# A change to a kernel

A Trainium2 kernel in raw Bass. Each change is traced through the code before it is run; then its result is given, and at the end why.

## The inputs

From the reference program:

~~~python
D_MODEL = 2048
BATCH = 1
SEQ = 512
DEPTH = 1
GRID_W = 64
CTX_LEN = 256
N_HEADS = 16
QK_NOPE = 128
QK_ROPE = 64
V_DIM = 128
Q_LORA = 512
KV_LORA = 512
ROPE_THETA = 10000.0
N_FOURIER_GROUPS = 4
FOURIER_GROUP_DIM = 256
FOURIER_DIM = N_FOURIER_GROUPS * FOURIER_GROUP_DIM
KV_END = KV_LORA + QK_ROPE
IN_SPLITS = (KV_LORA, KV_END, KV_END + Q_LORA, KV_END + Q_LORA + FOURIER_DIM,
             KV_END + Q_LORA + FOURIER_DIM + D_MODEL)
IN_DIM = KV_END + Q_LORA + FOURIER_DIM + 2 * D_MODEL
PEER_HEADS = 8
N_KEYS = 128
N_EXPERTS = N_KEYS * N_KEYS
PEER_KEY_DIM = 256
PEER_HALF = PEER_KEY_DIM // 2
PEER_TOPK = 16
Q_BLOCK = 128
TOKEN_BLOCK = 128
DEEPNORM_ALPHA = (2.0 * DEPTH) ** 0.25
DEEPNORM_BETA = (8.0 * DEPTH) ** -0.25
EPS = 1e-6
kernel_name = 'hybrid_mla_fnet_peer_dit_block'
_drawn_inputs = setup_inputs
def setup_inputs(seed: int = 0) -> dict:
    key = jax.random.key(seed)
    ks = jax.random.split(key, 24)
    L, D = DEPTH, D_MODEL
    def nrm(k, shape, s):
        return jax.random.normal(k, shape, jnp.float32) * s
    return {
        'x': nrm(ks[0], (BATCH, SEQ, D), 1.0),
        'c': nrm(ks[1], (BATCH, D), 1.0),
        'ctx': nrm(ks[2], (BATCH, CTX_LEN, D), 1.0),
        'c_ctx': nrm(ks[3], (D,), 1.0),
        'w_mod': nrm(ks[4], (L, D, 6 * D), 0.5 * D ** -0.5),
        'b_mod': nrm(ks[5], (L, 6 * D), 0.01),
        'w_in': nrm(ks[6], (L, D, IN_DIM), D ** -0.5),
        'b_in': nrm(ks[7], (L, IN_DIM), 0.01),
        'q_norm_g': 1.0 + nrm(ks[8], (L, Q_LORA), 0.01),
        'w_uq': nrm(ks[9], (L, Q_LORA, N_HEADS * (QK_NOPE + QK_ROPE)), Q_LORA ** -0.5),
        'kv_norm_g': 1.0 + nrm(ks[10], (L, KV_LORA), 0.01),
        'w_ukv': nrm(ks[11], (L, KV_LORA, N_HEADS * (QK_NOPE + V_DIM)), KV_LORA ** -0.5),
        'w_o_mla': nrm(ks[12], (L, N_HEADS * V_DIM, D), (N_HEADS * V_DIM) ** -0.5),
        'w_fourier': nrm(ks[13], (L, FOURIER_DIM, D), FOURIER_DIM ** -0.5),
        'w_out': nrm(ks[14], (L, D, D), DEEPNORM_BETA * D ** -0.5),
        'ln1_g': 1.0 + nrm(ks[15], (L, D), 0.01),
        'ln1_b': nrm(ks[16], (L, D), 0.01),
        'peer_wq': nrm(ks[17], (L, D, PEER_HEADS * PEER_KEY_DIM), D ** -0.5),
        'peer_keys': nrm(ks[18], (L, PEER_HEADS, 2, N_KEYS, PEER_HALF), PEER_HALF ** -0.5),
        'peer_u': nrm(ks[19], (L, N_EXPERTS, D), D ** -0.5),
        'peer_v': nrm(ks[20], (L, N_EXPERTS, D), DEEPNORM_BETA * PEER_HEADS ** -0.5),
        'ln2_g': 1.0 + nrm(ks[21], (L, D), 0.01),
        'ln2_b': nrm(ks[22], (L, D), 0.01),
    }
def setup_inputs(seed=0):
    import zlib
    import numpy as np
    out = dict(_drawn_inputs(seed))
    spreads = {}
    factors = {'ctx': 8.0,
     'c_ctx': 6.689,
     'b_mod': 8.0,
     'b_in': 8.0,
     'q_norm_g': 8.0,
     'w_uq': 8.0,
     'kv_norm_g': 8.0,
     'ln1_g': 29.01,
     'ln1_b': 30.325,
     'ln2_g': 30.124,
     'ln2_b': 31.216,
     'peer_wq': 8.0,
     'peer_keys': 8.0,
     'peer_u': 8.0,
     'peer_v': 8.0}
    for name, (base, spread) in spreads.items():
        noise = np.random.default_rng([zlib.crc32(name.encode()), seed]).standard_normal(out[name].shape)
        drawn = base * np.exp(spread * noise) if base else spread * noise
        out[name] = __import__('jax').numpy.asarray(drawn.astype(out[name].dtype))
    for name, factor in factors.items():
        out[name] = (out[name] * factor).astype(out[name].dtype)
    return out
~~~

## The kernel

This version passes the check below. Parts that the changes do not touch are left out, as marked.

~~~python
import concourse.bass as bass
from concourse import mybir
import numpy as np
from contextlib import ExitStack
fp32 = mybir.dt.float32
f32r = mybir.dt.float32r
u32 = mybir.dt.uint32
ALU = mybir.AluOpType
ACT = mybir.ActivationFunctionType
AX = mybir.AxisListType
P = 128
D, T, TC = 2048, 512, 256
DC, TB, CB = D // P, T // P, TC // P
# ... lines 14 to 20 left out
PH, NK, TOPK = 8, 128, 16
EPS = 1e-6
ALPHA = 2.0 ** 0.25
GRID_W = 64
C_KR = LORA
C_CQ = LORA + ROPE
C_F = C_CQ + LORA
C_GA = C_F + FD
M_SH1, M_SC1, M_G1, M_SH2, M_SC2, M_G2 = (DC * k for k in range(6))
V_C, V_CC, V_QG, V_KVG, V_BKV, V_BKR, V_BR = 0, 16, 32, 36, 40, 44, 45
V_ROWS = V_BR + 44
# ... lines 32 to 39 stand in the diff
LATE = P0 + P1
SLOTS = PH * TOPK
# ... lines 42 to 45 left out
def constants():
    ident = np.eye(P, dtype=np.float32)
# ... lines 48 to 55 left out
    col = (pos % GRID_W).astype(np.float32)
# ... lines 57 to 65 left out
    iota = np.tile(np.arange(P, dtype=np.float32), (P, 1))
    return {"k_ident": ident, "k_swap": swap, "k_rot": rot, "k_dft_t": dft_t.astype(np.float32),
            "k_dft_c": dft_c.astype(np.float32), "k_iota": iota}
class Tally:
    def __init__(self, eng, sem):
        self.eng, self.sem, self.at, self.n = eng, sem, 0, 0
    def inc(self, ins):
        ins.then_inc(self.sem, 1)
        self.at, self.n = self.at + 1, self.n + 1
    def link(self, ins):
        self.inc(ins)
        self.eng.wait_ge(self.sem, self.at)
def mm3(pe, out, lh, ll, rh, rl, first, last):
    pe.matmul(out, lh, rh, start=first, stop=False)
    pe.matmul(out, lh, rl, start=False, stop=False)
    return pe.matmul(out, ll, rh, start=False, stop=last)
def layer_kernel(nc, a, out):
    ctx = ExitStack()
    BASE = 16640
    def sb(name, kb, shape, dt=fp32):
        return nc.alloc_sbuf_tensor_at(name, shape, dt, offset=BASE + int(kb * 1024))
    def sem(name):
        return ctx.enter_context(nc.semaphore(name))
# ... lines 89 to 94 stand in the diff
        vecT = sb("vecT", 0.5, [P, V_ROWS])
        bmodT = sb("bmodT", 1, [P, 96])
        modT = sb("modT", 1.5, [P, 96, 2])
# ... lines 98 to 101 left out
        mv = sb("mv", 4.125, [P, 8, 2])
        vare = sb("vare", 4.1875, [P, 8])
        rstd = sb("rstd", 4.21875, [P, 8])
        mhalf = sb("mhalf", 4.25, [P, 8])
        rmx = sb("rmx", 4.28125, [P, 8])
        nmx = sb("nmx", 4.3125, [P, 8])
# ... lines 108 to 113 stand in the diff
        hxh, hxl = sb("hxh", 96, [P, DC, T], f32r), sb("hxl", 128, [P, DC, T], f32r)
# ... lines 115 to 163 left out
        xres = sb("xres", 56, [P, TB, D])
# ... lines 165 to 167 left out
        xn2 = sb("xn2", 160, [P, TB, D])
        h2h, h2l = sb("h2h", 104, [P, DC, T], f32r), sb("h2l", 8, [P, DC, T], f32r)
        aff2 = [sb(f"aff2_{s}", 40 + 2 * s, [P, T]) for s in range(2)]
        w2raw = [sb(f"w2raw{s}", 40 + 8 * s, [P, DC, P]) for s in range(2)]
# ... lines 172 to 174 left out
        keyh, keyl = sb("keyh", 136, [P, 2 * PH, P], f32r), sb("keyl", 144, [P, 2 * PH, P], f32r)
        pq = [[sb(f"pq{p}{s}", 152 + 4 * s + 2 * p, [P, T], f32r) for s in range(2)] for p in range(2)]
# ... lines 177 to 195 stand in the diff
        identr = sb("identr", 203, [P, P], f32r)
# ... lines 197 to 226 stand in the diff
        q_parts = [(raw_q[:, :, :, 0:NOPE], 0, 2 * NOPE), (raw_q[:, :, :, NOPE:QK], 2 * NOPE, 2 * QK)]
        pb = [pp[k // 2][:, 512 * (k % 2):512 * (k % 2) + 512] for k in range(8)]
# ... lines 229 to 237 left out
        w_in_ = [sem(f"w_in{s}") for s in range(2)]
# ... lines 239 to 247 left out
        mu_prod, mu_red, mu_sum, mu_set = sem("mu_prod"), sem("mu_red"), sem("mu_sum"), sem("mu_set")
# ... lines 249 to 261 left out
        x1_set, x1_stored, xn2_set = sem("x1_set"), sem("x1_stored"), sem("xn2_set")
# ... lines 263 to 275 stand in the diff
        v_in = [sem(f"v_in{s}") for s in range(2)]
# ... lines 277 to 285 left out
        NPX = 49
        FIRST_ST = 9
        MG1 = 16
        MU = 2 * MG1
        WB = NPX + 4 * DC
        SS = QK ** -0.5
        @block.sync
        def _(sp):
            def row(n0, n1, src):
# ... lines 295 to 385 left out
            NM = NPX + 2 * DC
            sp.wait_ge(w_lo, NM - 1)
            sp.dma_start(wraw[1][:, :, :], wout_v[:, :, 0:P]).then_inc(w_in_[1], 16)
            sp.wait_ge(w_lo, NM)
            sp.dma_start(wraw[0][:, :, :], wout_v[:, :, P:2 * P]).then_inc(w_in_[0], 16)
            sp.wait_ge(w_used, NM)
# ... lines 392 to 399 stand in the diff
                sp.wait_ge(w_lo, 2 * i + NM)
                sp.dma_start(wraw[0][:, :, :], wout_v[:, :, bass.ds(i * (2 * P) + P, P)]).then_inc(w_in_[0], 16)
# ... lines 402 to 408 stand in the diff
            sp.wait_ge(h2_split, DC)
            sp.wait_ge(keys_turned, 4)
# ... lines 411 to 429 stand in the diff
            def route_store(n, s, k):
                if k == 0:
                    sp.wait_ge(r_set, n)
                i = slice(32 * k, 32 * k + 32)
                sp.dma_start(route_d[:, i, bass.ds(4 * (n - 16), RT)], route[s][:, i, :]).then_inc(r_stored[s], 16)
            sp.wait_ge(sc_done, 2 * PH)
# ... lines 436 to 444 left out
            def route_steps(r, first=False):
                for k in range(8):
# ... lines 447 to 450 left out
                    elif not first:
                        route_store(32 * r, 1, k)
                    pre_store(i, k % 2)
            route_steps(0, first=True)
            with sp.Fori(1, TD // RT // 2) as r:
                route_steps(r)
            for k in range(2):
                pre_load(LATE + 2 + k, k)
                route_store(GROUPS, 1, 2 * k)
                route_store(GROUPS, 1, 2 * k + 1)
                pre_store(LATE + k, k)
            with sp.Fori(LATE // 2 + 1, LATE // 2 + 3) as i:
                for s in range(2):
                    pre_load(2 * i + 2 + s, s)
                    pre_store(2 * i + s, s)
# ... lines 466 to 470 left out
            def coef_loads(n, s, half):
                at = bass.ds(2 * n - NK * half, 2)
# ... lines 473 to 527 left out
        def _(pool):
# ... lines 529 to 557 left out
            def inv_std(k, n):
                pool.wait_ge(var_set, n)
                pool.tensor_tensor(rstd[:, k:k + 1], vare[:, k:k + 1], mhalf[:, k:k + 1], ALU.pow).then_inc(rstd_set, 1)
            for n, k in enumerate(LN_ORDER):
                inv_std(k, 4 + n)
# ... lines 563 to 572 stand in the diff
            def gather_u(k):
                if k >= 4:
                    pool.wait_ge(ring_used, k - 3)
                pool.indirect_dma_start(ring[k % 4][:, :], None, u_rows, bass.IndirectOffsetOnAxis(
                    ap=sidx[:, k:k + 1], axis=0)).then_inc(ring_in[k % 4], 16)
            def gather_v(k):
# ... lines 579 to 600 stand in the diff
                inv_std(b, 12 + b)
        @block.scalar
        def _(act):
# ... lines 604 to 784 left out
            NM, NO = NPX + 2 * DC, NPX + 3 * DC
# ... lines 786 to 798 left out
            def out_block(n, s):
# ... lines 800 to 802 left out
                act.activation(ybuf[1 - s][:, :], pb[s][:, :], ACT.Identity,
                               scale=modT[:, bass.ds(n + M_G1, 1), 0:1].rearrange("p a b -> p (a b)")).then_inc(w_out_, 1)
# ... lines 805 to 814 left out
# ... lines 815 to 828 stand in the diff
                act.wait_ge(keys_turned, k + 1)
                act.activation(keyh[:, 4 * k:4 * k + 4, :], pb[4 + k][:, :].rearrange("p (n k) -> p n k", n=4),
                               ACT.Copy).then_inc(key_hi, 1)
            act.wait_ge(x1_stored, 16 * TB)
            def q_split(b, s, at):
                act.wait_ge(w_in_[s], at)
                act.wait_ge(w_used, b - 1)
                act.activation(w2h[s][:, :, :], w2raw[s][:, :, :], ACT.Copy).then_inc(w_hi, 1)
            def q_block(n, s):
# ... lines 838 to 840 left out
                act.activation(pq[0][s][:, :], pb[s][:, :], ACT.Copy).then_inc(pq_hi, 1)
            def keep_score(n, s):
                act.wait_ge(sc_done, n + 1)
# ... lines 844 to 926 stand in the diff
                    act.wait_ge(w_used, WB + n - 1)
                act.activation(vDh[s][:, :, :], vraw[s][:, :, :], ACT.Copy).then_inc(w_hi, 1)
# ... lines 929 to 953 left out
        def _(dve):
# ... lines 955 to 1169 left out
            def lo(dst, src, hi):
                return dve.tensor_tensor(dst, src, hi.bitcast(fp32), ALU.subtract)
# ... lines 1172 to 1187 left out
            NM, NO = NPX + 2 * DC, NPX + 3 * DC
# ... lines 1189 to 1242 left out
            def variance(k, t, parts=None):
                if parts is None:
                    parts = stats[:, k, :, :]
                    for q in range(4):
                        ins = dve.bn_stats(stats[:, k, q, :], t[:, 512 * q:512 * q + 512])
# ... lines 1248 to 1257 left out
            def norm1_out(b):
# ... lines 1259 to 1261 left out
                variance(4 + b, xres[:, b, :])
            def norm2(b):
                k = 4 + b
                dve.wait_ge(rstd_set, 4 + LN_ORDER.index(k))
                dve.tensor_scalar(xn2[:, b, :], xres[:, b, :], mv[:, k, 0:1], rstd[:, k:k + 1], ALU.subtract,
                                  ALU.mult).then_inc(xn2_set, 1)
            dve.wait_ge(y_added, DC)
            dve.wait_ge(ln_in, 32)
            norm1(0)
# ... lines 1271 to 1288 left out
            def q_split(b, s):
                dve.wait_ge(w_hi, b + 1)
                lo(w2l[s][:, :, :], w2raw[s][:, :, :], w2h[s][:, :, :]).then_inc(w_lo, 1)
# ... lines 1292 to 1306 left out
# ... lines 1307 to 1345 stand in the diff
                tk.link(dve.tensor_copy(bposf[:, :, :, :], bpos[:, :, :, :]))
# ... lines 1347 to 1358 stand in the diff
                tk.link(dve.reciprocal(smalls[:, 2, :], smalls[:, 1, :]))
# ... lines 1360 to 1403 stand in the diff
                dve.wait_ge(ring_in[k % 4], 16 * (at // 4) + 16)
                if k == 0:
                    dve.tensor_scalar(t, g, scoef[:, 0:1], None, ALU.mult).then_inc(ring_used, 1)
                else:
                    dve.wait_ge(ring_used, at)
# ... lines 1409 to 1504 left out
        def _(pe):
# ... lines 1506 to 1648 left out
                def turn(n):
                    pe.wait_ge(prob_set, 8 * p + n + 1)
                    if n >= 1 or not isinstance(p, int) or p > 0:
                        pe.wait_ge(pT_lo, 8 * p + n)
                    for k in range(KB):
                        mm = pe.transpose(pp[3][:, P * k:P * k + P], prob[n % 2][:, P * k:P * k + P], ident[:, :])
                    mm.then_inc(p_turned, 1)
# ... lines 1656 to 1730 left out
            NM, NO = NPX + 2 * DC, NPX + 3 * DC
# ... lines 1732 to 1781 left out
            pe.wait_ge(xn2_set, TB)
            for c in range(DC):
# ... lines 1784 to 1790 stand in the diff
                for n in range(4):
                    mm = pe.transpose(pb[4 + k][:, P * n:P * n + P], keys[:, 4 * k + n, :], ident[:, :])
                mm.then_inc(keys_turned, 1)
            pe.wait_ge(h2_affine, DC)
# ... lines 1795 to 1830 left out
# ... lines 1831 to 1866 stand in the diff
                for c in range(4 * k, 4 * k + 4):
                    o = pb[6 + k % 2][:, P * (c % 4):P * (c % 4) + P]
                    pe.matmul(o, h2h[:, c, 0:TS], identr[:, :], start=True, stop=False)
# ... lines 1870 to 1883 stand in the diff
                mm.then_inc(ch_turned, 1)
            def routing(g, s):
                pe.wait_ge(one_set, g + 1)
                if not isinstance(g, int) or g >= 2:
# ... lines 1888 to 1895 stand in the diff
                    for q in range(RI):
                        pre_quarter(2 * r + P0 + k, k, q)
                        routing(8 * r + 4 * k + q, q % 2)
            pe.wait_ge(ch_set, DB)
# ... lines 1900 to 1902 left out
            with pe.Fori(LATE // 2, NK // 2 - 1) as i:
# ... lines 1904 to 1910 stand in the diff
                    mm = mm3(pe, pb[(6 * half + j) % 8][:, :], coh[s][:, u, t], col[s][:, u, t], vDh[s][:, u, d],
# ... lines 1912 to 1916 left out
            def down_pair(n, s, half):
# ... lines 1918 to 1920 left out
# ... lines 1921 to 1927 stand in the diff
# ... lines 1928 to 1985 left out
~~~

## The check

Each version is built for the chip and then run in the instruction-level simulator with its race detector on. The run must end, and the outputs must be finite and agree with the reference within bounds. A version can fail by a data race, a semaphore race, a deadlock, NaN or inf, wrong values, a read of memory that it has not written, or a refusal by the build. The simulator fills memory that was never written with NaN and refuses most reads of bytes that still belong to an earlier tile. The race detector takes semaphore waits and drains, with what follows from them, as order. Queue order serves between TensorE's matmuls and transposes, except in the row-tile case below; on another engine it does not order a compute instruction's write after an earlier compute instruction's read, whatever the distance. It also counts as data races, when nothing orders them, two engines on one PSUM bank and 32-partition quadrant, reads included; two matmuls from different row tiles of one tiling mode into one bank and quadrant; and two Pool instructions in which different Q7 cores both read or both write the same 16 partitions, the cores being counted from each operand's start partition. A wait on an engine's compute instruction covers its earlier compute instructions. Most reads of SBUF or PSUM bytes last written under another tensor's name are refused, padding included.

## Change 1, to the kernel above

~~~diff
--- before.py
+++ after.py
@@ -32,8 +32,9 @@
 TS = P
 TD = T - TS
 DB = TD // P
-TK_FIRST, TK_REST = 8, 6
-P0 = TK_FIRST + TK_REST * DB
+TK = 10
+P0 = TK * (DB + 1)
+QD = D // 4
 RI = 4
 GROUPS = TD // 4
 P1 = GROUPS // RI
@@ -89,6 +90,7 @@
     with ctx:
         px_d = nc.dram_tensor("px_scratch", [FD // P + 2 * DC, P, T], fp32, kind="Internal").ap()
         x1_d = nc.dram_tensor("x1_scratch", [T, D], fp32, kind="Internal").ap()
+        mod_d = nc.dram_tensor("mod_scratch", [2, D], fp32, kind="Internal").ap()
         gelu_d = nc.dram_tensor("gelu_scratch", [P, NK, TD], fp32, kind="Internal").ap()
         route_d = nc.dram_tensor("route_scratch", [NK, NK, TD], fp32, kind="Internal").ap()
         ident = sb("ident", 0, [P, P])
@@ -108,6 +110,7 @@
         rsum = sb("rsum", 4.34375, [P, 8])
         rinv = sb("rinv", 4.375, [P, 8])
         silu_t = sb("silu_t", 4.5, [P, 2 * DC])
+        mod2 = sb("mod2", 4.75, [P, 2, DC])
         xtok = sb("xtok", 8, [P, TB, D])
         ctok = sb("ctok", 40, [P, CB, D])
         wm = [sb(f"wm{s}", 56 + 16 * s, [P, DC, 256]) for s in range(2)]
@@ -177,19 +180,19 @@
         score = sb("score", 168, [P, TB, 2 * PH, NK])
         sc1 = sb("tk_sc1", 40, [P, 2 * PH, NK])
         sc2 = sb("tk_sc2", 48, [P, 2 * PH, NK])
+        cand = sb("tk_cand", 40, [P, PH, 256])
+        cand2 = sb("tk_cand2", 48, [P, PH, 256])
+        pick = sb("tk_pick", 40, [P, PH * TOPK, TOPK])
         top = sb("tk_top", 56, [P, 2 * PH, TOPK])
         topi = sb("tk_topi", 57, [P, 2 * PH, TOPK], u32)
         topf = sb("tk_topf", 58, [P, 2 * PH, TOPK])
-        cand = sb("tk_cand", 59, [P, PH, 256])
-        cand2 = sb("tk_cand2", 67, [P, PH, 256])
-        best = sb("tk_best", 75, [P, PH, TOPK])
-        besti = sb("tk_besti", 75.5, [P, PH, TOPK], u32)
-        bpos = sb("tk_bpos", 76, [P, 2, PH, TOPK], u32)
-        bposf = sb("tk_bposf", 77, [P, 2, PH, TOPK])
-        pick = sb("tk_pick", 78, [P, PH * TOPK, TOPK])
-        chosen = sb("tk_chosen", 86, [P, 3, PH * TOPK])
-        smalls = sb("tk_smalls", 87.5, [P, 3, PH])
-        wait_pad = sb("wait_pad", 87.875, [P, 1])
+        best = sb("tk_best", 59, [P, PH, TOPK])
+        besti = sb("tk_besti", 59.5, [P, PH, TOPK], u32)
+        bpos = sb("tk_bpos", 60, [P, 2, PH, TOPK], u32)
+        bposf = sb("tk_bposf", 61, [P, 2, PH, TOPK])
+        chosen = sb("tk_chosen", 62, [P, 3, PH * TOPK])
+        smalls = sb("tk_smalls", 63.5, [P, 3, PH])
+        wait_pad = sb("wait_pad", 63.875, [P, 1])
         iota = sb("iota", 88, [P, P])
         chT = sb("chT", 89, [P, 3, TD])
         h2tok = sb("h2tok", 104, [P, DC, T])
@@ -197,30 +200,28 @@
         sidx = sb("sidx", 7, [P, SLOTS], u32)
         sw = sb("sw", 7.5, [P, SLOTS])
         dots, scoef = sb("dots", 206, [P, SLOTS]), sb("scoef", 206.5, [P, SLOTS])
-        chwh, chwl = sb("chwh", 200, [P, TD], f32r), sb("chwl", 201.5, [P, TD], f32r)
-        oneJe = [sb(f"oneJe{s}", 84 + 2 * s, [P, 4, P]) for s in range(2)]
-        oneI = [sb(f"oneI{s}", 40 + 2 * s, [P, 4, P], f32r) for s in range(2)]
-        oneJh = [sb(f"oneJh{s}", 44 + 2 * s, [P, 4, P], f32r) for s in range(2)]
-        oneJl = [sb(f"oneJl{s}", 48 + 2 * s, [P, 4, P], f32r) for s in range(2)]
+        oneJ = [sb(f"oneJ{s}", 40 + 2 * s, [P, 4, P]) for s in range(2)]
+        oneI = [sb(f"oneI{s}", 44 + 2 * s, [P, 4, P]) for s in range(2)]
         RT = 64
-        route = [sb(f"route{s}", (168, 52)[s], [P, NK, RT]) for s in range(2)]
-        pu = [sb(f"pu{s}", 136 + 8 * s, [P, D]) for s in range(2)]
-        pT = sb("pT", 96, [P, DC, P])
-        pTuh, pTul = sb("pTuh", 152, [P, DC, P], f32r), sb("pTul", 160, [P, DC, P], f32r)
+        route = [sb(f"route{s}", (168, 48)[s], [P, NK, RT]) for s in range(2)]
+        pu = [sb(f"pu{s}", 136 + 8 * s, [P, 4, QD]) for s in range(2)]
+        pT = [sb(f"pT{s}", 152 + 8 * s, [P, DC, P]) for s in range(2)]
+        pTul = [sb(f"pTul{s}", 152 + 8 * s, [P, DC, P], f32r) for s in range(2)]
+        pTuh = [sb(f"pTuh{s}", (96, 80)[s], [P, DC, P], f32r) for s in range(2)]
         act_g = [sb(f"act_g{s}", (5.5, 204)[s], [P, TD]) for s in range(2)]
         ring = [sb(f"ring{k}", (168, 176, 184, 56)[k], [P, D]) for k in range(4)]
         vraw = [sb(f"vraw{s}", 40 + 8 * s, [P, 2, HALF]) for s in range(2)]
         gel = [sb(f"gel{s}", 64 + 3 * s, [P, 2, TD]) for s in range(2)]
         wt = [sb(f"wt{s}", 70 + 3 * s, [P, 2, TD]) for s in range(2)]
         coh = [sb(f"coh{s}", 76 + 3 * s, [P, 2, TD], f32r) for s in range(2)]
-        col = [sb(f"col{s}", 82 + 3 * s, [P, 2, TD], f32r) for s in range(2)]
+        col = [sb(f"col{s}", (200, 82)[s], [P, 2, TD], f32r) for s in range(2)]
         vDh = [sb(f"vDh{s}", (88, 8)[s], [P, 2, HALF], f32r) for s in range(2)]
         vDl = [sb(f"vDl{s}", (192, 16)[s], [P, 2, HALF], f32r) for s in range(2)]
         ln2_g, ln2_b = sb("ln2_g_b", 24, [P, D]), sb("ln2_b_b", 32, [P, D])
         g2row = sb("g2row", 96, [P, D])
         acc = sb("acc", 104, [P, TB, D])
         xfin = sb("xfin", 136, [P, TB, D])
-        diag2 = sb("diag2", 200, [P, 4, P])
+        diag2 = sb("diag2", 85, [P, 4, P])
         affc = [sb(f"affc{s}", 5.5 + s, [P, TC]) for s in range(2)]
         pp = [ctx.enter_context(nc.psum_tensor(f"pp{k}", [P, 1024], fp32)) for k in range(4)]
         raw_q = praw_q[:, :, :].rearrange("p c (h n) -> p c h n", h=2)
@@ -263,13 +264,14 @@
         h2_turned, h2_affine, h2_hi, h2_split = (sem(n) for n in ("h2_turned", "h2_affine", "h2_hi", "h2_split"))
         keys_in, keys_turned, key_hi, key_lo = (sem(n) for n in ("keys_in", "keys_turned", "key_hi", "key_lo"))
         pq_hi, sc_done, sc_set = sem("pq_hi"), sem("sc_done"), sem("sc_set")
-        tk_chain, iota_in, tk_diff, tk_exp, tk_chosen, ch_turned, ch_set, chw_hi, chw_set = (
-            sem(n) for n in ("tk_chain", "iota_in", "tk_diff", "tk_exp", "tk_chosen", "ch_turned", "ch_set", "chw_hi", "chw_set"))
+        tk_chain, iota_in, tk_diff, tk_exp, tk_chosen, ch_turned, ch_set = (
+            sem(n) for n in ("tk_chain", "iota_in", "tk_diff", "tk_exp", "tk_chosen", "ch_turned", "ch_set"))
         one_set, r_done, r_set = sem("one_set"), sem("r_done"), sem("r_set")
         r_stored = [sem(f"r_stored{s}") for s in range(2)]
         ring_in = [sem(f"ring_in{k}") for k in range(4)]
         ring_used = sem("ring_used")
-        u_half, pre_raw = sem("u_half"), sem("pre_raw")
+        u_half = sem("u_half")
+        mod_kept, mod_in = sem("mod_kept"), sem("mod_in")
         u_in = [sem(f"u_in{s}") for s in range(2)]
         g_stored = [sem(f"g_stored{s}") for s in range(2)]
         u_turned, u_hi, u_lo, a_done, gelu_set = (sem(n) for n in ("u_turned", "u_hi", "u_lo", "a_done", "gelu_set"))
@@ -392,8 +394,18 @@
             sp.dma_start(xres[:, :, :], a["x"][0].rearrange("(b p) d -> p b d", p=P)).then_inc(res_in, 16)
             sp.wait_ge(m_lo, DC)
             sp.wait_ge(mu_red, 48)
+            sp.wait_ge(mu_set, 3)
+            for w, at in enumerate((M_SH2, M_SC2)):
+                sp.dma_start(mod_d[w].rearrange("(c p) -> p c", p=P), modT[:, at:at + DC, 0],
+                             allow_slow_non_contiguous=True).then_inc(mod_kept, 16)
             sp.dma_start(ln_g[:, :], a["ln1_g"][0:1, :].to_broadcast([P, D])).then_inc(ln_in, 16)
             sp.dma_start(ln_b[:, :], a["ln1_b"][0:1, :].to_broadcast([P, D])).then_inc(ln_in, 16)
+            sp.wait_ge(mod_kept, 32)
+            for k in range(4):
+                for w in range(2):
+                    sp.dma_start(mod2[32 * k:32 * k + 32, w, :],
+                                 mod_d[w, QD * k:QD * k + QD].rearrange("(c r) -> r c", r=32),
+                                 allow_slow_non_contiguous=True).then_inc(mod_in, 16)
             with sp.Fori(1, DC // 2) as i:
                 sp.wait_ge(w_lo, 2 * i + NM - 1)
                 sp.dma_start(wraw[1][:, :, :], wout_v[:, :, bass.ds(i * (2 * P), P)]).then_inc(w_in_[1], 16)
@@ -402,7 +414,7 @@
             for b in range(TB):
                 sp.wait_ge(x1_set, b + 1)
                 sp.dma_start(x1_d[P * b:P * b + P, :], xres[:, b, :]).then_inc(x1_stored, 16)
-            wq_v = a["peer_wq"][0].rearrange("(c p) n -> p c n", p=P)
+            wq_v = [a["peer_wq"][0][QD * k:QD * k + QD].rearrange("(c r) n -> r c n", r=32) for k in range(4)]
             NO = NM + DC
             sp.wait_ge(x1_set, TB)
             sp.dma_start(keys[:, :, :], a["peer_keys"][0].rearrange("h p k d -> k (h p) d")).then_inc(keys_in, 16)
@@ -411,19 +423,23 @@
             with sp.Fori(0, DC // 2) as i:
                 for s in (1, 0):
                     sp.wait_ge(w_lo, 2 * i + NO - s)
-                    sp.dma_start(w2raw[s][:, :, :], wq_v[:, :, bass.ds(i * (2 * P) + (1 - s) * P, P)]).then_inc(w_in_[s], 16)
+                    for k in range(4):
+                        sp.dma_start(w2raw[s][32 * k:32 * k + 32, :, :],
+                                     wq_v[k][:, :, bass.ds(i * (2 * P) + (1 - s) * P, P)]).then_inc(w_in_[s], 16)
                     mod_unit(2 * i + 49 - s, 4 - s, 2 * i + 48 - s)
             sp.wait_ge(mu_red, 64)
             sp.dma_start(iota[:, :], a["k_iota"]).then_inc(iota_in, 16)
             u_v = a["peer_u"][0].rearrange("(i j) d -> i j d", j=NK)
             v_v = a["peer_v"][0].rearrange("(i j) d -> i j d", j=NK)
-            flat = lambda t, k: t[bass.ds(k, 1)].rearrange("a j d -> (a j) d")
+            u_quarter = [u_v[:, :, QD * k:QD * k + QD].rearrange("i (b s) d -> i s b d", s=32) for k in range(4)]
             for ss in g_stored:
                 sp.sem_inc(ss, 16)
             def pre_load(i, s):
                 if not isinstance(i, int) or i >= 2:
                     sp.wait_ge(u_turned, 2 * i - 2)
-                sp.dma_start(pu[s][:, :], flat(u_v, i)).then_inc(u_in[s], 16)
+                for k in range(4):
+                    sp.dma_start(pu[s][32 * k:32 * k + 32, :, :],
+                                 u_quarter[k][bass.ds(i, 1)].rearrange("a s b d -> (a s) b d")).then_inc(u_in[s], 16)
             def pre_store(i, s):
                 sp.wait_ge(gelu_set, i + 1)
                 sp.dma_start(gelu_d[:, bass.ds(i, 1), :].rearrange("j a t -> j (a t)"), act_g[s][:, :]).then_inc(g_stored[s], 16)
@@ -563,10 +579,10 @@
             with pool.Fori(0, DC // 2) as m:
                 for s in (3, 4):
                     unit(s, 16 * m + 16)
-            def u_low(i, h):
+            def u_low(i, s, h):
                 c = slice(8 * h, 8 * h + 8)
                 pool.wait_ge(u_hi, 2 * i + h + 1)
-                pool.tensor_tensor(pTul[:, c, :], pT[:, c, :], pTuh[:, c, :].bitcast(fp32),
+                pool.tensor_tensor(pTul[s][:, c, :], pT[s][:, c, :], pTuh[s][:, c, :].bitcast(fp32),
                                    ALU.subtract).then_inc(u_lo, 1)
             u_rows = a["peer_u"][0]
             v_rows = a["peer_v"][0]
@@ -579,22 +595,17 @@
                 pool.wait_ge(ring_used, SLOTS + k - 3)
                 pool.indirect_dma_start(ring[k % 4][:, :], None, v_rows, bass.IndirectOffsetOnAxis(
                     ap=sidx[:, k:k + 1], axis=0)).then_inc(ring_in[k % 4], 16)
-            with pool.Fori(0, LATE + 2) as i:
-                u_low(i, 0)
-                u_low(i, 1)
+            with pool.Fori(0, LATE // 2) as i:
+                for s in range(2):
+                    for h in range(2):
+                        u_low(2 * i + s, s, h)
             pool.wait_ge(tk_chosen, 2)
             for ss in r_stored:
                 pool.wait_ge(ss, 64 * (TD // RT // 2) + 16)
-            k = 0
-            for i in range(LATE + 2, NK):
+            for i in range(LATE, NK):
                 for h in range(2):
-                    u_low(i, h)
-                    if k < SLOTS and (2 * i + h) % 6 != 5:
-                        gather_u(k)
-                        k += 1
-            while k < SLOTS:
-                gather_u(k)
-                k += 1
+                    u_low(i, i % 2, h)
+                    gather_u(2 * (i - LATE) + h)
             for k in range(SLOTS):
                 gather_v(k)
             for b in range(TB):
@@ -815,14 +826,14 @@
             w_split(NM + 15, 0, 16 * 50)
             out_block(14, 1)
             out_block(15, 0)
-            act.wait_ge(mu_set, 3)
+            act.wait_ge(mod_in, 16 * 8)
             for c in range(DC):
                 s = c % 2
                 act.wait_ge(h2_turned, c + 1)
                 if c >= 2:
                     act.wait_ge(h2_split, c - 1)
-                act.activation(aff2[s][:, :], pb[s][:, :], ACT.Identity, scale=modT[:, M_SC2 + c, 0:1],
-                               bias=modT[:, M_SH2 + c, 0:1]).then_inc(h2_affine, 1)
+                act.activation(aff2[s][:, :], pb[s][:, :], ACT.Identity, scale=mod2[:, 1, c:c + 1],
+                               bias=mod2[:, 0, c:c + 1]).then_inc(h2_affine, 1)
                 act.wait_ge(h2_affine, c + 1)
                 act.activation(h2h[:, c, :], aff2[s][:, :], ACT.Copy).then_inc(h2_hi, 1)
             for k in range(4):
@@ -844,83 +855,74 @@
                 act.activation(score[:, :, bass.ds(n, 1), :].rearrange("p b a k -> p b (a k)"),
                                pb[2 + s][:, :].rearrange("p (b k) -> p b k", b=TB), ACT.Copy).then_inc(sc_set, 1)
             act.wait_ge(h2_split, DC)
-            q_split(NO, 1, 16 * 49)
-            q_split(NO + 1, 0, 16 * 51)
+            q_split(NO, 1, 16 * 48 + 64)
+            q_split(NO + 1, 0, 16 * 50 + 64)
             q_block(0, 1)
             with act.Fori(0, DC // 2 - 1) as i:
-                q_split(2 * i + NO + 2, 1, 16 * i + 16 * 50)
+                q_split(2 * i + NO + 2, 1, 64 * i + 16 * 48 + 128)
                 q_block(2 * i + 1, 0)
                 keep_score(2 * i, 1)
-                q_split(2 * i + NO + 3, 0, 16 * i + 16 * 52)
+                q_split(2 * i + NO + 3, 0, 64 * i + 16 * 50 + 128)
                 q_block(2 * i + 2, 1)
                 keep_score(2 * i + 1, 0)
             q_block(15, 0)
             keep_score(14, 1)
             keep_score(15, 0)
-            def pre_copy(i, h):
+            def pre_hi(i, s, h):
                 act.wait_ge(u_turned, 2 * i + h + 1)
-                if not isinstance(i, int) or i >= 1:
-                    act.wait_ge(u_lo, 2 * i - 1 + h)
-                act.activation(pT[:, 8 * h:8 * h + 8, :], pp[h][:, :].rearrange("p (c j) -> p c j", c=8),
-                               ACT.Copy).then_inc(pre_raw, 1)
-            def pre_hi(i, h):
-                act.wait_ge(pre_raw, 2 * i + h + 1)
-                if not isinstance(i, int) or i >= 1:
-                    act.wait_ge((u_half, a_done)[h], i)
-                act.activation(pTuh[:, 8 * h:8 * h + 8, :], pT[:, 8 * h:8 * h + 8, :], ACT.Copy).then_inc(u_hi, 1)
+                if not isinstance(i, int) or i >= 2:
+                    act.wait_ge((u_half, a_done)[h], i - 1)
+                act.activation(pTuh[s][:, 8 * h:8 * h + 8, :], pT[s][:, 8 * h:8 * h + 8, :], ACT.Copy).then_inc(u_hi, 1)
             def pre_gelu(i, s):
                 act.wait_ge(a_done, i + 1)
                 act.wait_ge(g_stored[s], 8 * (i - s) + 16)
                 act.activation(act_g[s][:, :], pb[4 + s][:, 0:TD], ACT.Gelu).then_inc(gelu_set, 1)
             act.wait_ge(mu_red, 64)
             act.activation(identr[:, :], ident[:, :], ACT.Copy)
-            for h in range(2):
-                pre_copy(0, h)
-                pre_hi(0, h)
-            def top_block(i, s, exp=None):
-                pre_copy(i + 1, 0)
-                pre_hi(i + 1, 0)
+            pre_hi(0, 0, 0)
+            pre_hi(0, 0, 1)
+            pre_hi(1, 1, 0)
+            def up_block(i, s, exp=None):
+                pre_hi(i + 1, 1 - s, 1)
                 if exp is not None:
                     act.wait_ge(tk_diff, exp)
                     act.activation(best[:, :, :], best[:, :, :], ACT.Exp).then_inc(tk_exp, 1)
-                pre_copy(i + 1, 1)
+                pre_hi(i + 2, s, 0)
                 pre_gelu(i, s)
-                pre_hi(i + 1, 1)
-            for i in range(TK_FIRST):
-                top_block(i, i % 2, 1 if i == 5 else None)
+            for i in range(TK):
+                up_block(i, i % 2, 1 if i == TK - 2 else None)
                 if 2 <= i < 6:
                     k = i - 2
                     act.wait_ge(h2_turned, DC + k + 1)
                     act.activation(h2tok[:, 4 * k:4 * k + 4, 0:TS],
                                    pb[6 + k % 2][:, :].rearrange("p (c d) -> p c d", c=4), ACT.Copy).then_inc(h2_hi, 1)
             with act.Fori(0, DB) as b:
-                for k in range(TK_REST):
-                    top_block(b * TK_REST + TK_FIRST + k, k % 2, b + 2 if k == 3 else None)
+                for k in range(TK):
+                    up_block(b * TK + TK + k, k % 2, b + 2 if k == TK - 2 else None)
             act.wait_ge(ch_set, DB)
-            act.activation(chwh[:, :], chT[:, 2, :], ACT.Copy).then_inc(chw_hi, 1)
             def keep_route(g, k, slot, q):
                 act.wait_ge(r_done, g + 1)
                 act.activation(route[slot][:, :, 4 * q:4 * q + 4].rearrange("p i t -> p t i"),
                                pb[k][:, :].rearrange("p (t i) -> p t i", t=4), ACT.Copy).then_inc(r_set, 1)
             def route_part(r):
                 for k in range(8):
-                    slot, i = k // 4, 8 * r + P0 + k
+                    slot, i, s = k // 4, 8 * r + P0 + k, k % 2
                     if k % 4 == 0:
                         act.wait_ge(r_stored[slot], 64 * r + 16)
+                    pre_hi(i + 1, 1 - s, 1)
                     for q in range(RI):
-                        if q % 2 == 1:
-                            pre_copy(i + 1, q // 2)
+                        if q == 2:
+                            pre_hi(i + 2, s, 0)
                         if q == 3:
-                            pre_gelu(i, k % 2)
-                        if q % 2 == 1:
-                            pre_hi(i + 1, q // 2)
+                            pre_gelu(i, s)
                         keep_route(32 * r + 4 * k + q, 6 + q % 2, slot, 4 * (k % 4) + q)
             with act.Fori(0, TD // RT // 2) as r:
                 route_part(r)
             with act.Fori(LATE // 2, NK // 2 - 1) as i:
                 for s in range(2):
-                    top_block(2 * i + s, s)
-            top_block(NK - 2, 0)
+                    up_block(2 * i + s, s)
+            pre_hi(NK - 1, 1, 1)
+            pre_gelu(NK - 2, 0)
             def down_v(n, s):
                 act.wait_ge(v_in[s], 8 * (n - s) + 16)
                 if not isinstance(n, int) or n >= 2:
@@ -1307,39 +1309,73 @@
             mod_reduce(63, 4, 1)
             mod_finish(3 * DC, DC, 6)
             G2 = 2 * PH
-            def top16(vals, spare, best_v, best_i, n, tk):
-                dve.memset(wait_pad[:, :], 0.0)
+            def best8(vals, best_v, at, n):
                 for g in range(n):
-                    ins = dve.max(best_v[:, g, 0:8], vals[:, g, :])
-                tk.link(ins)
-                dve.memset(wait_pad[:, :], 0.0)
-                for g in range(n):
+                    ins = dve.max(best_v[:, g, at:at + 8], vals[:, g, :])
+                return ins
+            def places8(vals, best_v, best_i, at, g0, g1):
+                for g in range(g0, g1):
+                    ins = dve.max_index(best_i[:, g, at:at + 8], best_v[:, g, at:at + 8], vals[:, g, :])
+                return ins
+            def strike8(vals, spare, best_v, best_i, g0, g1):
+                for g in range(g0, g1):
                     dve.max_index(best_i[:, g, 0:8], best_v[:, g, 0:8], vals[:, g, :])
                     ins = dve.match_replace(spare[:, g, :], best_v[:, g, 0:8], vals[:, g, :], -3.0e38)
-                tk.link(ins)
+                return ins
+            def pad():
                 dve.memset(wait_pad[:, :], 0.0)
-                for g in range(n):
-                    ins = dve.max(best_v[:, g, 8:16], spare[:, g, :])
-                tk.link(ins)
-                dve.memset(wait_pad[:, :], 0.0)
-                for g in range(n):
-                    ins = dve.max_index(best_i[:, g, 8:16], best_v[:, g, 8:16], spare[:, g, :])
-                tk.link(ins)
-                dve.memset(wait_pad[:, :], 0.0)
+            def u_turn(i, s, h):
+                c = slice(8 * h, 8 * h + 8)
+                dve.wait_ge(u_in[s], 32 * (i - s) + 64)
+                if not isinstance(i, int) or i >= 2:
+                    dve.wait_ge((u_half, a_done)[h], i - 1)
+                dve.transpose(pT[s][:, c, :].rearrange("p c (b j) -> p b c j", b=4),
+                              pu[s][:, :, 256 * h:256 * h + 256].rearrange("p b (c j) -> p b c j", j=32)).then_inc(u_turned, 1)
             dve.wait_ge(sc_set, G2)
+            u_turn(0, 0, 0)
+            u_turn(0, 0, 1)
+            u_turn(1, 1, 0)
             dve.wait_ge(iota_in, 16)
             LINKS = 21
-            def top_experts(b):
+            def top_experts(b, i):
                 tk = Tally(dve, tk_chain)
+                def turn(n):
+                    u_turn(i + (n + 3) // 2, (n + 3) // 2 % 2, (n + 3) % 2)
                 tk.at = b * LINKS
+                turn(0)
                 tk.link(dve.tensor_copy(sc1[:, :, :], score[:, bass.ds(b, 1), :, :].rearrange("p a g k -> p (a g) k")))
-                top16(sc1, sc2, top, topi, G2, tk)
+                pad()
+                tk.link(best8(sc1, top, 0, G2))
+                turn(1)
+                strike8(sc1, sc2, top, topi, 0, 4)
+                turn(2)
+                strike8(sc1, sc2, top, topi, 4, 8)
+                turn(3)
+                strike8(sc1, sc2, top, topi, 8, 12)
+                turn(4)
+                tk.link(strike8(sc1, sc2, top, topi, 12, 16))
+                turn(5)
+                tk.link(best8(sc2, top, 8, G2))
+                turn(6)
+                places8(sc2, top, topi, 8, 0, 8)
+                turn(7)
+                tk.link(places8(sc2, top, topi, 8, 8, 16))
                 dve.tensor_copy(topf[:, :, :], topi[:, :, :])
                 tv = top[:, :, :].rearrange("p (h w) k -> p w h k", w=2)
                 tk.link(dve.tensor_tensor(cand[:, :, :].rearrange("p h (a b) -> p h a b", a=TOPK),
                                           tv[:, 0].unsqueeze(3).to_broadcast([P, PH, TOPK, TOPK]),
                                           tv[:, 1].unsqueeze(2).to_broadcast([P, PH, TOPK, TOPK]), ALU.add))
-                top16(cand, cand2, best, besti, PH, tk)
+                turn(8)
+                tk.link(best8(cand, best, 0, PH))
+                turn(9)
+                strike8(cand, cand2, best, besti, 0, 4)
+                turn(10)
+                tk.link(strike8(cand, cand2, best, besti, 4, 8))
+                turn(11)
+                tk.link(best8(cand2, best, 8, PH))
+                turn(12)
+                tk.link(places8(cand2, best, besti, 8, 0, 8))
+                turn(13)
                 dve.tensor_scalar(bpos[:, 0, :, :], besti[:, :, :], 4, None, ALU.logical_shift_right)
                 tk.link(dve.tensor_scalar(bpos[:, 1, :, :], besti[:, :, :], 15, None, ALU.bitwise_and))
                 dve.tensor_copy(smalls[:, 0, :], best[:, :, 0])
@@ -1347,12 +1383,15 @@
                 dve.tensor_tensor(best[:, :, :], best[:, :, :], smalls[:, 0, :].unsqueeze(2).to_broadcast([P, PH, TOPK]),
                                   ALU.subtract).then_inc(tk_diff, 1)
                 for w in range(2):
+                    turn(14 + 3 * w)
                     tk.link(dve.tensor_tensor(
                         pick[:, :, :], bposf[:, w, :, :].rearrange("p h k -> p (h k)").unsqueeze(2).to_broadcast([P, PH * TOPK, TOPK]),
                         iota[:, 0:TOPK].unsqueeze(1).to_broadcast([P, PH * TOPK, TOPK]), ALU.is_equal))
+                    turn(15 + 3 * w)
                     pv = pick[:, :, :].rearrange("p (h k) m -> p h k m", h=PH)
                     tf = topf[:, :, :].rearrange("p (h w) k -> p w h k", w=2)
                     tk.link(dve.tensor_tensor(pv, pv, tf[:, w].unsqueeze(2).to_broadcast([P, PH, TOPK, TOPK]), ALU.mult))
+                    turn(16 + 3 * w)
                     tk.link(dve.tensor_reduce(chosen[:, w, :], pick[:, :, :], AX.X, ALU.add))
                 dve.wait_ge(tk_exp, b + 1)
                 tk.link(dve.tensor_reduce(smalls[:, 1, :], best[:, :, :], AX.X, ALU.add))
@@ -1360,44 +1399,51 @@
                 tk.link(dve.tensor_tensor(chosen[:, 2, :].rearrange("p (h k) -> p h k", h=PH), best[:, :, :],
                                           smalls[:, 2, :].unsqueeze(2).to_broadcast([P, PH, TOPK]), ALU.mult))
                 assert tk.n == LINKS, tk.n
-            top_experts(0)
+            top_experts(0, 0)
             dve.scalar_tensor_tensor(out=sidx[:, :], in0=chosen[:, 0, :], scalar=float(NK), in1=chosen[:, 1, :],
                                      op0=ALU.mult, op1=ALU.add).then_inc(tk_chosen, 1)
             dve.tensor_copy(sw[:, :], chosen[:, 2, :]).then_inc(tk_chosen, 1)
             with dve.Fori(0, DB) as b:
-                top_experts(b + 1)
+                top_experts(b + 1, TK * b + TK)
                 dve.sem_inc(tk_chosen, 1)
                 dve.wait_ge(ch_turned, b + 1)
                 dve.tensor_copy(chT[:, :, bass.ts(b, P)], pb[7][:, 0:3 * P].rearrange("p (w t) -> p w t", w=3)).then_inc(ch_set, 1)
-            dve.wait_ge(chw_hi, 1)
-            lo(chwl[:, :], chT[:, 2, :], chwh[:, :]).then_inc(chw_set, 1)
-            dve.wait_ge(chw_set, 1)
             def one_hots(g, s):
                 if not isinstance(g, int) or g >= 2:
                     dve.wait_ge(r_done, g - 1)
-                toks = bass.ds(4 * g, 4)
-                key = iota[:, :].unsqueeze(1).to_broadcast([P, 4, P])
-                dve.tensor_tensor(oneJe[s][:, :, :], key, chT[:, 1, toks].unsqueeze(2).to_broadcast([P, 4, P]),
-                                  ALU.is_equal).then_inc(tk_chain, 1)
-                dve.tensor_tensor(oneI[s][:, :, :], key, chT[:, 0, toks].unsqueeze(2).to_broadcast([P, 4, P]), ALU.is_equal)
-                dve.wait_ge(tk_chain, TB * LINKS + g + 1)
-                dve.tensor_tensor(oneJh[s][:, :, :], oneJe[s][:, :, :],
-                                  chwh[:, toks].bitcast(fp32).unsqueeze(2).to_broadcast([P, 4, P]), ALU.mult)
-                dve.tensor_tensor(oneJl[s][:, :, :], oneJe[s][:, :, :],
-                                  chwl[:, toks].bitcast(fp32).unsqueeze(2).to_broadcast([P, 4, P]), ALU.mult).then_inc(one_set, 1)
-            one_hots(0, 0)
-            one_hots(1, 1)
-            with dve.Fori(1, GROUPS // 2) as i:
-                one_hots(2 * i, 0)
-                one_hots(2 * i + 1, 1)
+                for t in range(4):
+                    at = bass.ds(4 * g + t, 1)
+                    dve.tensor_scalar(oneJ[s][:, t, :], iota[:, :], chT[:, 1, at], chT[:, 2, at], ALU.is_equal, ALU.mult)
+                dve.tensor_tensor(oneI[s][:, :, :], iota[:, :].unsqueeze(1).to_broadcast([P, 4, P]),
+                                  chT[:, 0, bass.ds(4 * g, 4)].unsqueeze(2).to_broadcast([P, 4, P]),
+                                  ALU.is_equal).then_inc(one_set, 1)
+            def route_block(i, s, g):
+                one_hots(g, 0)
+                one_hots(g + 1, 1)
+                u_turn(i + 1, 1 - s, 1)
+                one_hots(g + 2, 0)
+                one_hots(g + 3, 1)
+                u_turn(i + 2, s, 0)
+            route_block(P0, 0, 0)
+            route_block(P0 + 1, 1, 4)
+            with dve.Fori(1, P1 // 2) as r:
+                for s in range(2):
+                    route_block(2 * r + P0 + s, s, 8 * r + 4 * s)
             def chunks(t):
-                return t[:, :].rearrange("p (c d) -> p c d", c=DC)
-            dve.wait_ge(h2_hi, DC + 4)
-            for k in range(SLOTS):
+                return t[:, :].rearrange("p (a c r) -> p c a r", a=4, r=32)
+            def dot(k):
                 dve.wait_ge(ring_in[k % 4], 16 * (k // 4) + 16)
                 dve.scalar_tensor_tensor(out=chunks(ring[k % 4]), in0=chunks(ring[k % 4]), scalar=1.0,
-                                         in1=h2tok[:, :, 0:TS], op0=ALU.mult, op1=ALU.mult,
-                                         accum_out=dots[:, k:k + 1]).then_inc(ring_used, 1)
+                                         in1=h2tok[:, :, 0:TS].rearrange("p c (a r) -> p c a r", a=4), op0=ALU.mult,
+                                         op1=ALU.mult, accum_out=dots[:, k:k + 1]).then_inc(ring_used, 1)
+            dve.wait_ge(h2_hi, DC + 4)
+            for i in range(LATE, NK):
+                if i + 1 < NK:
+                    u_turn(i + 1, (i + 1) % 2, 1)
+                dot(2 * (i - LATE))
+                if i + 2 < NK:
+                    u_turn(i + 2, i % 2, 0)
+                dot(2 * (i - LATE) + 1)
             def axpy(k):
                 at = SLOTS + k
                 g, t = ring[k % 4][:, :], acc[:, 0, :]
@@ -1784,7 +1830,8 @@
                 if c >= 2:
                     pe.wait_ge(h2_affine, c - 1)
                 for b in range(TB):
-                    mm = pe.transpose(pb[c % 2][:, P * b:P * b + P], xn2[:, b, P * c:P * c + P], ident[:, :])
+                    mm = pe.transpose(pb[c % 2][:, P * b:P * b + P],
+                                      xn2[:, b, :].rearrange("p (a c r) -> p c a r", a=4, r=32)[:, c], ident[:, :])
                 mm.then_inc(h2_turned, 1)
             pe.wait_ge(keys_in, 16)
             for k in range(4):
@@ -1831,36 +1878,21 @@
             mod_sum(62, 0, 6, 28)
             key_scores(DC - 1, 0)
             mod_sum(63, 1, 6, 30)
-            def pre_turn(i, s, q):
-                if q == 0:
-                    pe.wait_ge(u_in[s], 8 * (i - s) + 16)
-                if q % 2 == 0 and (not isinstance(i, int) or i >= 1):
-                    pe.wait_ge(pre_raw, 2 * i - 1 + q // 2)
-                for c in range(4 * q, 4 * q + 4):
-                    mm = pe.transpose(pb[q][:, P * (c % 4):P * (c % 4) + P], pu[s][:, P * c:P * c + P], ident[:, :])
-                if q % 2 == 1:
-                    mm.then_inc(u_turned, 1)
-            def pre_up(i, s, q):
+            def pre_quarter(i, s, q):
                 if q == 0 and (not isinstance(i, int) or i >= 2):
                     pe.wait_ge(gelu_set, i - 1)
                 if q % 2 == 0:
                     pe.wait_ge(u_lo, 2 * i + 1 + q // 2)
                 for c in range(4 * q, 4 * q + 4):
-                    mm = mm3(pe, pb[4 + s][:, 0:TD], pTuh[:, c, :], pTul[:, c, :], h2h[:, c, TS:T], h2l[:, c, TS:T],
+                    mm = mm3(pe, pb[4 + s][:, 0:TD], pTuh[s][:, c, :], pTul[s][:, c, :], h2h[:, c, TS:T], h2l[:, c, TS:T],
                              c == 0, c == DC - 1)
                 if q % 2 == 1:
                     mm.then_inc((u_half, a_done)[q // 2], 1)
-            def pre_quarter(i, s, q, last=False):
-                if not last:
-                    pre_turn(i + 1, 1 - s, q)
-                pre_up(i, s, q)
-            def pre_block(i, s, last=False):
+            def pre_block(i, s):
                 for q in range(4):
-                    pre_quarter(i, s, q, last)
+                    pre_quarter(i, s, q)
             pe.wait_ge(w_out_, NO + DC)
             pe.wait_ge(sc_set, 2 * PH)
-            for q in range(4):
-                pre_turn(0, 0, q)
             def tokens_turn(k):
                 if k >= 2:
                     pe.wait_ge(h2_hi, DC + k - 1)
@@ -1870,14 +1902,14 @@
                     mm = pe.matmul(o, h2l[:, c, 0:TS], identr[:, :], start=False, stop=True)
                 mm.then_inc(h2_turned, 1)
             pe.wait_ge(mu_set, 4)
-            for i in range(TK_FIRST):
+            for i in range(TK):
                 pre_block(i, i % 2)
                 if 2 <= i < 6:
                     tokens_turn(i - 2)
             pe.wait_ge(h2_hi, DC + 4)
             with pe.Fori(0, DB) as b:
-                for k in range(TK_REST):
-                    pre_block(TK_REST * b + TK_FIRST + k, k % 2)
+                for k in range(TK):
+                    pre_block(TK * b + TK + k, k % 2)
                 pe.wait_ge(tk_chosen, b + 3)
                 for w in range(3):
                     mm = pe.transpose(pb[7][:, P * w:P * w + P], chosen[:, w, :], ident[:, :])
@@ -1888,8 +1920,7 @@
                     pe.wait_ge(r_set, g - 1)
                 for t in range(4):
                     o = pb[6 + s][:, P * t:P * t + P]
-                    pe.matmul(o, oneJh[s][:, t, :], oneI[s][:, t, :], start=True, stop=False)
-                    mm = pe.matmul(o, oneJl[s][:, t, :], oneI[s][:, t, :], start=False, stop=True)
+                    mm = pe.matmul(o, oneJ[s][:, t, :], oneI[s][:, t, :], start=True, stop=True)
                 mm.then_inc(r_done, 1)
             def route_part(r):
                 for k in range(2):
@@ -1904,7 +1935,7 @@
                 for s in range(2):
                     pre_block(2 * i + s, s)
             pre_block(NK - 2, 0)
-            pre_block(NK - 1, 1, True)
+            pre_block(NK - 1, 1)
             def down_tile(s, half, j, start, stop):
                 t, d = slice(P * (j // 2), P * (j // 2) + P), slice(512 * (j % 2), 512 * (j % 2) + 512)
                 for u in range(2):
@@ -1921,7 +1952,6 @@
                 mm.then_inc(w_used, 1)
             pe.wait_ge(r_set, GROUPS)
             down_ready(0)
-            pe.wait_ge(pre_raw, 2 * NK)
             for j in range(TILES):
                 if j >= 4:
                     pe.wait_ge(gelu_set, NK - 5 + j)
~~~

### Trace

1. Hunks, in order.
 - Constants: TK=10 and QD=512. P0=10*(3+1)=40, P1=24, LATE=64 (before: 26, 24, 50).
 - New DRAM `mod_d` and new tile `mod2` at 4.75.
 - Top-k tiles repacked into 40 to 64. `oneJ`/`oneI` take 40 to 48, route[1] 48 to 80. `pT[s]` and `pTul[s]` share 152+8s; `pTuh` sits at 96 and 80. `col[0]` moves to 200 and `diag2` to 85.
 - Semaphores: chw_* and `pre_raw` go; `mod_kept` and `mod_in` come.
 - SP: mod round trip, wq in four quarter loads, peer_u in four quarter loads.
 - Pool: `u_low` doubled by s, first loop cut to `LATE // 2` pairs, gathers two per tile.
 - ACT: `mod2` in the affine, new `w_in_` counts, `pre_copy` dropped.
 - DVE: `u_turn` does the 32x32 transposes, interleaved with top-k, one-hots and dots.
 - PE: permuted xn2 transpose, no `pre_turn`, a single routing matmul in place of two, `pre_raw` wait removed.

2. Dimension order. `pu[32k+s, b, d]` holds expert 32b+s, dim 512k+d. The VectorE transpose works on 32x32 blocks, so pT[32k+r, c, 32b+s] is dim 512k+32c+r. wq quarters "(c r) n -> r c n" give the same map. xn2 viewed "(a c r)", taken at c, gives output partition 32a+r at dim 512a+32c+r. `mod2[32k+r, w, c]` reads mod_d at 512k+32c+r. `chunks` uses "p c a r" on the ring against h2tok "(a r)". All five agree.

3. `mod2`. The store waits `mu_set` 3, the loads wait `mod_kept` 32 = two stores, and ACT waits `mod_in` 128 = eight loads. Bytes 4.75 to 4.875 lie past silu_t (ends 4.625). Whether DVE reaches `mu_set` 3 without the later wout blocks rests on lines left out.

4. `w_in_` counts. The first wq load of slot 1 moves it from 768 to 832 = 16*48+64; trip i waits 64i+16*48+128. Slot 0 begins at 16*50. Each wait is a full sum over four DMAs. Closed.

5. Up-projection buffers. `u_turn(i,s,h)` waits `u_in[s]` at 32*(i-s)+64: 64 for tile 0, 128 for tile 2. `pre_load(i)` waits u_turned 2i-2, both halves of tile i-2. pT[s] is overwritten only after u_half/a_done reach i-1, tile i-2 done; `pre_hi` has the same guard for pTuh[s]. pTul over pT: Pool reads pT after u_hi, writes pTul in place, and PE reads pTul after u_lo. Names match at each read.

6. Turn numbering. turn(0) is (i+1, half 1), turn(19) is (i+11, half 0): twenty halves, ten tiles. The last top_experts has i=30 and ends at (41,0); route_block(40) goes on with (41,1), and route_block(63) ends at (65,0). The late loop begins with (65,1) and ends at (127,1). No gap.

7. Top-k. Links: 6 to the cand add, 4 for the second top-16, 2 for bpos/bposf, 6 in the w loop, 3 at the end: 21 = LINKS. sc1, cand and pick share 40 to 48, with a link after the last read of each. ACT's exp sits in block 8 after pre_hi(9,1), which needs turn(16); tk_diff comes before turn(14). No cycle there.

8. Does `one_hots(0,0)` read chT unordered, now that the chw_set wait is gone? Tokens 0 to 3 were written at b=0, and later `tk.link` waits cover that copy. Tokens from 256 are read at g>=64 after r_done, behind PE's `ch_set` DB. Closed.

9. Route phase, step i, g=4(i-40). ACT: pre_hi(i+1,1), keeps g and g+1, pre_hi(i+2,0), keep g+2, pre_gelu(i), keep g+3. DVE turns (i+1,1) after one_hots(g+1), which needs only routing(g-1). PE finishes quarter 3 before routing(g+3), so pre_gelu(i) can run. No cycle inside tiles 40 to 63.

10. The end of the route phase. Pool: `with pool.Fori(0, LATE // 2) as i` runs u_low for tiles 0 to 63, leaving u_lo at 128. Next it waits `64 * (TD // RT // 2) + 16` = 208 on each r_stored. ACT's first `r_stored[slot]` wait of 64*0+16 shows a starting 16, so 208 takes 192 more: four stores of 16 in each of three r trips. For slot 1, the trips r=1 and r=2 store the two earlier fills with `route_store(32 * r, 1, k)`. The last fill is stored only in SP's `for k in range(2)` with GROUPS=96.

11. SP in that loop, k=0:
 - `pre_load(LATE + 2 + k, k)` is tile 66, waiting u_turned 130, both halves of tile 64. route_block(62) turns (64,0) and route_block(63) turns (64,1), so it passes.
 - route_store parts 0 and 1 wait r_set 96, met after tile 63's keeps. r_stored[1] can reach 144+32=176.
 - `pre_store(LATE + k, k)` waits `gelu_set, i + 1` with i=64, that is 65.
 Parts 2 and 3 come only at k=1, behind that wait.

12. Can gelu_set reach 65? pre_gelu(64) waits a_done 65. PE's tile 64 waits u_lo 2*64+1=129 at quarter 0. The only writer of u_lo is Pool's `u_low`, and u_low(64) sits in `for i in range(LATE, NK)`, after the wait for 208. Pool therefore needs 208 on r_stored[1], SP holds at 176 until gelu_set 65, ACT needs a_done 65, PE needs u_lo 129, and Pool stands still.

13. Does another increment break it? `r_stored` grows only through route_store, all on SP's in-order program, and the printed loop puts pre_store(64) before parts 2 and 3. Before the change Pool ran `Fori(0, LATE + 2)`, covering tiles LATE and LATE+1, exactly the two that this SP loop stores. The new loop stops two tiles earlier, while SP's loop is unchanged. The cycle holds on every schedule.

14. Remaining places. The late gathers wait for dot(k-4), two DVE iterations back, so they are sound in themselves. `col[0]` takes 200 to 203 below identr at 203; col[1] ends at 85, where diag2 begins. The removed `pre_raw` wait guarded banks 0 to 3, which no up-projection transpose writes now.

15. Weighing: layout, counts and aliases hold where printed. The certain fault is the four-engine circular wait at tile 64 (Pool on r_stored[1], SP on gelu_set, ACT on a_done, PE on u_lo). The forecast is that the run stops there, with no output written.

Verdict before the run: it deadlocks (chance of passing: 4 in 100).

### Result

The version was refused by the build.

~~~text
AssertionError: scalar_tensor_tensor: in0 lowers to [[2048, 128], [32, 16], [512, 4], [1, 32]], which has 3 free dimensions of more than one element; the compiler back end takes at most two besides the partition dimension (contiguous dimensions merge: slice or rearrange the operand so that they do, or issue one scalar_tensor_tensor per outer index) (the compiler back end: "ScalarTensorTensor instruction requires 2D or 3D inputs")
  line 2013, in kernel: layer_kernel(nc, aps, out)
  line 955, in layer_kernel: @block.vector
  line 1443, in _: dot(2 * (i - LATE))
  line 1436, in dot: dve.scalar_tensor_tensor(out=chunks(ring[k % 4]), in0=chunks(ring[k % 4]), scalar=1.0,
~~~

## Trying a fix

The message names `dot` at line 1436. `chunks` now views a row as `p c a r`, with dim 512a+32c+r: steps 32, 512 and 1, counts 16, 4 and 32. No two merge, so `scalar_tensor_tensor` gets three free dimensions where two are allowed. The changed view set this off; the one for `sidx` has one free dimension. This repair keeps the order that h2tok holds. A `tensor_tensor` takes three free dimensions, as the cand add does, and a `tensor_reduce` over the contiguous row then gives the dot, with a semaphore wait between them. The build stopped before any run, so the cycle of steps 10 to 13 remains. Covering tiles 64 and 65 on Pool would not do: u_turn(66,0) follows dot(0). SP must store all four parts of route[1] before `pre_store(LATE + k, k)`.

~~~diff
--- before.py
+++ after.py
@@ -271,5 +271,5 @@
         ring_in = [sem(f"ring_in{k}") for k in range(4)]
         ring_used = sem("ring_used")
-        u_half = sem("u_half")
+        u_half, dot_mul = sem("u_half"), sem("dot_mul")
         mod_kept, mod_in = sem("mod_kept"), sem("mod_in")
         u_in = [sem(f"u_in{s}") for s in range(2)]
@@ -471,8 +471,8 @@
             with sp.Fori(1, TD // RT // 2) as r:
                 route_steps(r)
+            for k in range(4):
+                route_store(GROUPS, 1, k)
             for k in range(2):
                 pre_load(LATE + 2 + k, k)
-                route_store(GROUPS, 1, 2 * k)
-                route_store(GROUPS, 1, 2 * k + 1)
                 pre_store(LATE + k, k)
             with sp.Fori(LATE // 2 + 1, LATE // 2 + 3) as i:
@@ -1434,7 +1434,8 @@
             def dot(k):
                 dve.wait_ge(ring_in[k % 4], 16 * (k // 4) + 16)
-                dve.scalar_tensor_tensor(out=chunks(ring[k % 4]), in0=chunks(ring[k % 4]), scalar=1.0,
-                                         in1=h2tok[:, :, 0:TS].rearrange("p c (a r) -> p c a r", a=4), op0=ALU.mult,
-                                         op1=ALU.mult, accum_out=dots[:, k:k + 1]).then_inc(ring_used, 1)
+                dve.tensor_tensor(chunks(ring[k % 4]), chunks(ring[k % 4]),
+                                  h2tok[:, :, 0:TS].rearrange("p c (a r) -> p c a r", a=4), ALU.mult).then_inc(dot_mul, 1)
+                dve.wait_ge(dot_mul, k + 1)
+                dve.tensor_reduce(dots[:, k:k + 1], ring[k % 4][:, :].unsqueeze(1), AX.X, ALU.add).then_inc(ring_used, 1)
             dve.wait_ge(h2_hi, DC + 4)
             for i in range(LATE, NK):
~~~

The product has three free dimensions and the sum one. `ring_used` still rises once per slot, after the last read of the ring. r_stored[1] reaches 208 once r_set is 96, so Pool goes on to tile 64 and the gathers. The added semaphore takes the place of removed ones. The PE block has not been built yet, and the new `mu_set` 3 wait on SP rests on left-out lines; either may show a further fault. A pass is somewhat more likely than not. Chance of passing: 60 in 100.

The patched version was refused by the build.

~~~text
AssertionError: matmul: the stationary operand (lhsT) lowers to [[8192, 128], [512, 4], [1, 32]], which must be a [K, M] pattern with exactly one free dimension (got 3 dims including the partition dim); slice or rearrange lhsT so its free dims merge (the compiler back end: "RHS AP can only have one free dimension")
  line 2014, in kernel: layer_kernel(nc, aps, out)
  line 1551, in layer_kernel: @block.tensor
  line 1834, in _: mm = pe.transpose(pb[c % 2][:, P * b:P * b + P],
~~~

### A second try, on top of the first

The first fault is gone: the vector block is built now, and a second refusal that it hid shows, in the tensor block. `pe.transpose` at line 1834 passes the xn2 view as the stationary operand. Taken at c, that view has 4 runs of 32 at a step of 512, after 128 partitions at a step of 8192; 32 is not followed by 32, so nothing merges, and only one free dimension is allowed. Change 1 brought that view. The repair must present the same columns, dim 512a+32c+r at 32a+r, in one free dimension; here that is one contiguous run. `norm2` writes xn2 anyway, so it can store a row in c, a, r order, one instruction per a with two free dimensions; the transpose then slices P*c again. The other stationary operands printed, such as oneJ, pTuh and chosen, are contiguous rows. That nothing else reads xn2 is likely, from left-out lines.

~~~diff
--- before.py
+++ after.py
@@ -1266,6 +1266,9 @@
                 k = 4 + b
                 dve.wait_ge(rstd_set, 4 + LN_ORDER.index(k))
-                dve.tensor_scalar(xn2[:, b, :], xres[:, b, :], mv[:, k, 0:1], rstd[:, k:k + 1], ALU.subtract,
-                                  ALU.mult).then_inc(xn2_set, 1)
+                for q in range(4):
+                    ins = dve.tensor_scalar(xn2[:, b, :].rearrange("p (c a r) -> p a c r", a=4, r=32)[:, q],
+                                            xres[:, b, QD * q:QD * q + QD].rearrange("p (c r) -> p c r", r=32),
+                                            mv[:, k, 0:1], rstd[:, k:k + 1], ALU.subtract, ALU.mult)
+                ins.then_inc(xn2_set, 1)
             dve.wait_ge(y_added, DC)
             dve.wait_ge(ln_in, 32)
@@ -1832,6 +1835,5 @@
                     pe.wait_ge(h2_affine, c - 1)
                 for b in range(TB):
-                    mm = pe.transpose(pb[c % 2][:, P * b:P * b + P],
-                                      xn2[:, b, :].rearrange("p (a c r) -> p c a r", a=4, r=32)[:, c], ident[:, :])
+                    mm = pe.transpose(pb[c % 2][:, P * b:P * b + P], xn2[:, b, P * c:P * c + P], ident[:, :])
                 mm.then_inc(h2_turned, 1)
             pe.wait_ge(keys_in, 16)
~~~

Slot 128c+32a+r of xn2 now holds dim 512a+32c+r, so slicing P*c gives the transpose what the refused view named, in one free dimension. The four writes fill the row, and `xn2_set` rises on the last, still once per block. The risks are what no run has tried yet: the `mu_set` 3 wait on SP, the repacked tiles and the stores moved forward in the first try. They rest partly on left-out lines, so a pass is only somewhat likely. Chance of passing: 62 in 100.

The patched version passed the check.

The run confirms, for the check, that no refusal, stall, race or wrong value is left; the patched version was not run on a chip. The patch cures both refusals and keeps the change. It gives up the fused multiply and sum in `dot` for two instructions and a wait, and uses four in `norm2`. Moving SP's stores was not tested alone. That nothing else reads `xn2` was a guess at left-out lines.

## Why change 1 failed

Two limits of the build decide the case, each taken from its message: at most two free dimensions of more than one element for an operand of `scalar_tensor_tensor`, and exactly one for the stationary operand of a TensorE matmul, which `pe.transpose` is here. Contiguous dimensions merge before the count. Before the change, the ring row and the slice of `xn2` at P*c were both contiguous runs, which kept the same two instructions legal.

On a chip. The build refuses this version, so no program exists and nothing reaches a chip.

The trace in hindsight. Step 2's index map is right, but it stopped short. It tested the views of the ring and of `xn2` only for matching indices and closed with "All five agree". The free dimensions that each instruction has to carry were not counted, although the strides follow from the printed `rearrange` calls.

Steps 10 to 13 named a circular wait at tile 64. Their numbers recount correctly (208, 176, gelu_set 65, u_lo 129), and the printed code bears the cycle out, but no run showed it: the build stopped first, and the first try already moved SP's stores. Step 15's forecast that the run stops at tile 64 is therefore false, as is the verdict of a deadlock: the failing version never ran, and no step weighed a refusal by the build. Step 15 also places ACT two waits too late. `up_block(64, 0)` calls `pre_hi(66, 0, 0)` before `pre_gelu(64, 0)`, and that call waits for u_turned 133. DVE gives that count only after `dot(0)`, which needs Pool's first gather. By the printed code ACT would therefore stop there, before its wait on a_done, and DVE belongs to the circle as well. The patched version passes with those stores ahead of `pre_store(LATE + k, k)`.

To carry over. When a change permutes an operand's view, merge its contiguous strides and count the free dimensions left for that instruction, for each operand, as well as checking that the indices match. For `scalar_tensor_tensor` the build takes at most two of more than one element, and for the stationary operand of a matmul (outside DoubleRow) or a TensorE transpose exactly one.
